# A change to a kernel

A Trainium2 kernel in raw Bass. Each change is traced through the code before it is run; then its result is given, and at the end why.

## The inputs

From the reference program:

~~~python
D_MODEL = 1024
BATCH = 1
SEQ = 512
DEPTH = 1
ATTN_HEADS = 8
HEAD_DIM = 64
ATTN_WIDTH = ATTN_HEADS * HEAD_DIM
IDX_HEADS = 8
IDX_DIM = 64
TOPK_MAX = 256
Q_BLOCK = 128
POOL_WINDOWS = (2, 4, 8, 16)
POOL_GROUPS = len(POOL_WINDOWS)
POOL_WIDTH = D_MODEL - ATTN_WIDTH
POOL_GROUP_DIM = POOL_WIDTH // POOL_GROUPS
REL_BUCKETS = 32
REL_MAX_DIST = 128
N_GROUPS = 4
EXPERTS_PER_GROUP = 8
N_EXPERTS = N_GROUPS * EXPERTS_PER_GROUP
TOP_K_INNER = 2
D_EXPERT = 256
LN_EPS = 1e-5
DEEPNORM_ALPHA = (2 * DEPTH) ** 0.25
DEEPNORM_BETA = (8 * DEPTH) ** -0.25
Q_OFF = 0
K_OFF = Q_OFF + ATTN_WIDTH
V_OFF = K_OFF + ATTN_WIDTH
IQ_OFF = V_OFF + ATTN_WIDTH
IK_OFF = IQ_OFF + IDX_HEADS * IDX_DIM
IW_OFF = IK_OFF + IDX_DIM
P_OFF = IW_OFF + IDX_HEADS
IN_WIDTH = P_OFF + POOL_WIDTH
kernel_name = 'hybrid_dsa_pool_hmoe_deepnorm'
_drawn_inputs = setup_inputs
def setup_inputs(seed: int = 0) -> dict:
    key = jax.random.key(seed)
    ks = jax.random.split(key, 17)
    nrm = lambda k, shape, s: jax.random.normal(k, shape, jnp.float32) * s
    col_scale = jnp.ones((IN_WIDTH,), jnp.float32).at[V_OFF:IQ_OFF].set(DEEPNORM_BETA)
    return {
        'x': nrm(ks[0], (BATCH, SEQ, D_MODEL), 1.0),
        'w_in': nrm(ks[1], (DEPTH, D_MODEL, IN_WIDTH), D_MODEL ** -0.5) * col_scale,
        'w_pool': nrm(ks[2], (DEPTH, POOL_GROUPS, POOL_GROUP_DIM, POOL_GROUP_DIM), POOL_GROUP_DIM ** -0.5),
        'pool_scale': 1.0 + nrm(ks[3], (DEPTH, POOL_WIDTH), 0.05),
        'w_out': nrm(ks[4], (DEPTH, D_MODEL, D_MODEL), D_MODEL ** -0.5) * DEEPNORM_BETA,
        'rel_bias': nrm(ks[5], (REL_BUCKETS, ATTN_HEADS), 0.5),
        'ln1_g': 1.0 + nrm(ks[6], (DEPTH, D_MODEL), 0.05),
        'ln1_b': nrm(ks[7], (DEPTH, D_MODEL), 0.02),
        'w_r1': nrm(ks[8], (DEPTH, D_MODEL, N_GROUPS), D_MODEL ** -0.5),
        'b_r1': nrm(ks[9], (DEPTH, N_GROUPS), 0.01),
        'w_r2': nrm(ks[10], (DEPTH, D_MODEL, N_EXPERTS), D_MODEL ** -0.5),
        'b_r2': nrm(ks[11], (DEPTH, N_EXPERTS), 0.01),
        'w_gate': nrm(ks[12], (DEPTH, N_EXPERTS, D_MODEL, D_EXPERT), D_MODEL ** -0.5),
        'w_up': nrm(ks[13], (DEPTH, N_EXPERTS, D_MODEL, D_EXPERT), D_MODEL ** -0.5),
        'w_down': nrm(ks[14], (DEPTH, N_EXPERTS, D_EXPERT, D_MODEL), D_EXPERT ** -0.5) * DEEPNORM_BETA,
        'ln2_g': 1.0 + nrm(ks[15], (DEPTH, D_MODEL), 0.05),
        'ln2_b': nrm(ks[16], (DEPTH, D_MODEL), 0.02),
    }
def setup_inputs(seed=0):
    import zlib
    import numpy as np
    out = dict(_drawn_inputs(seed))
    spreads = {}
    factors = {'pool_scale': 3.225, 'rel_bias': 2.778, 'b_r1': 29.891, 'b_r2': 8.0, 'ln2_b': 2.861}
    for name, (base, spread) in spreads.items():
        noise = np.random.default_rng([zlib.crc32(name.encode()), seed]).standard_normal(out[name].shape)
        drawn = base * np.exp(spread * noise) if base else spread * noise
        out[name] = __import__('jax').numpy.asarray(drawn.astype(out[name].dtype))
    for name, factor in factors.items():
        out[name] = (out[name] * factor).astype(out[name].dtype)
    return out
~~~

## The kernel

This version passes the check below. Parts that the changes do not touch are left out, as marked.

~~~python
import math
from contextlib import ExitStack
import numpy as np
import concourse.bass as bass
from concourse import mybir
F32 = mybir.dt.float32
F32R = mybir.dt.float32r
BF16 = mybir.dt.bfloat16
U32 = mybir.dt.uint32
I32 = mybir.dt.int32
ALU = mybir.AluOpType
ACT = mybir.ActivationFunctionType
AX = mybir.AxisListType
P = 128
SEQ = 512
D = 1024
NT = SEQ // P
KD = D // P
# ... lines 19 to 28 left out
IK_OFF = IQ_OFF + AW
IW_OFF = IK_OFF + HD
U_OFF = IW_OFF + HEADS
GROUPS = 4
PER_GROUP = 8
NE = GROUPS * PER_GROUP
DE = 256
ME = DE // P
CAP = 64
# ... lines 38 to 43 stand in the diff
BIG = 1e30
UNUSED = 4096
NONCAUSAL = -1e38
TAKEN = -3e38
TW = SEQ + P
SCALE = HD ** -0.5
def bucket_onehot():
    n = np.maximum(SEQ - 1 - np.arange(TW), 0)
    half = BUCKETS // 2
# ... lines 53 to 59 left out
def layer_kernel(nc, x, w_in, w_pool, pool_scale, w_out, rel_bias, ln1_g, ln1_b, w_r1, b_r1, w_r2, b_r2,
                 w_gate, w_up, w_down, ln2_g, ln2_b, onehot, headfix, out):
    ctx = ExitStack()
    with ctx:
        base = [(nc.sbuf_base + 63) // 64 * 64]
        KB = 1024
# ... lines 66 to 68 left out
        def at(name, offset, shape, dt=F32):
            return nc.alloc_sbuf_tensor_at(name, [P, *shape], dt, offset=base[0] + offset)
        SLOT = 3 * KD * DE * 4
        wgu, wd = [], []
        for j in range(SLOTS):
            wgu.append(at(f"wgu{j}", j * SLOT, [2, KD, DE]))
            wd.append(at(f"wd{j}", j * SLOT + 16 * KB, [ME, D]))
        o = SLOT
# ... lines 77 to 87 left out
        assert o <= 3 * SLOT + 7 * KB
# ... lines 89 to 92 left out
        assert o <= 4 * SLOT
        RB = KD * AW * 4
        ring = [at(f"ring{i}", 4 * SLOT + RB * i, [KD, AW]) for i in range(3)]
        ring_low = [at(f"ring_low{i}", 4 * SLOT + RB * i, [KD, AW], F32R) for i in range(3)]
        v_high = at("v_high", 4 * SLOT + 2 * RB, [KD, AW], F32R)
        wo = [at("wo0", 4 * SLOT + 2 * RB, [KD // 2, D]), at("wo1", 4 * SLOT, [KD // 2, D])]
        wo_low = [at("wo_low0", 4 * SLOT + 2 * RB, [KD // 2, D], F32R), at("wo_low1", 4 * SLOT, [KD // 2, D], F32R)]
        wo_high_at = [8 * KB, 12 * KB, 16 * KB, 20 * KB, 0, 4 * KB, 4 * SLOT + RB + 8 * KB, 4 * SLOT + RB + 12 * KB]
        wo_high = [at(f"wo_high{k}", wo_high_at[k], [D], F32R) for k in range(KD)]
        g1 = at("g1", 4 * SLOT + RB, [D])
        b1 = at("b1", 4 * SLOT + RB + 4 * KB, [D])
        yg = [[at(f"yg{t}_{c}", (2 * t + c) * 4 * KB, [D]) for c in range(2)] for t in range(NT)]
# ... lines 105 to 112 stand in the diff
        OSLOT = 4
        o = 6 * SLOT
        h = at("h", o, [NT, D])
        mix_low = at("mix_low", o, [NT, KD, P], F32R)
        o += 16 * KB
        xT_high = at("xT_high", o, [KD, SEQ], F32R)
        xT_low = at("xT_low", 8 * KB, [KD, SEQ], F32R)
        mix_high = at("mix_high", o, [KD, SEQ], F32R)
        xe = [at(f"xe{i}", o + 4 * KB * i, [D]) for i in range(2)]
        xeT = [at(f"xeT{i}", o + 8 * KB + 4 * KB * i, [KD, P]) for i in range(2)]
        o += 16 * KB
        wt_high = [at(f"wt_high{i}", o + 4 * KB * i, [KD, P], F32R) for i in range(2)]
# ... lines 125 to 131 stand in the diff
        relu = [at(f"relu{i}", o + 4 * KB + 2 * KB * i, [SEQ]) for i in range(4)]
# ... lines 133 to 138 stand in the diff
        hot_tok = at("hot_tok", o + 6 * KB, [NT, 2, NE])
        hot_rank = at("hot_rank", o + 7 * KB, [NT, 2, NE])
        at_rank = at("at_rank", o + 8 * KB, [NT, 2, CAP])
        iwT = at("iwT", o + 10 * KB, [SEQ])
        o += 12 * KB
        cursor = [o]
        def small(name, shape, dt=F32):
            n = int(np.prod(shape)) * (2 if dt == BF16 else 4)
            t = at(name, cursor[0], shape, dt)
            cursor[0] += (n + 31) // 32 * 32
            return t
        ident = small("ident", [P])
# ... lines 151 to 153 left out
        wpool_at = cursor[0]
# ... lines 155 to 160 left out
        wr = small("wr", [KD, GROUPS + NE])
        br = small("br", [GROUPS + NE])
# ... lines 163 to 173 left out
        iota_e = small("iota_e", [NE])
        gid = small("gid", [GROUPS, PER_GROUP])
        iota_r = small("iota_r", [CAP])
        gl = small("gl", [NT, 8])
        lf = small("lf", [NE])
# ... lines 179 to 185 left out
        lstf = small("lstf", [PAIRS])
        lsth = small("lsth", [PAIRS])
        row_from = small("row_from", [PAIRS], U32)
        row_to = small("row_to", [PAIRS], U32)
        zero = small("zero", [D // 4])
        rk = small("rk", [NT, 2])
        over = small("over", [NT, NE])
        over_e = small("over_e", [NT])
        pen = small("pen", [NE])
        hot = small("hot", [NT, 2, NE])
        hsum = small("hsum", [NT, NE])
        earlier = small("earlier", [NT + 1, NE])
        neg = small("neg", [NT, 2])
        zs = small("zs", [NT, 2])
# ... lines 200 to 208 stand in the diff
        brow = at("brow", 0, [TW])
        hot_c = at("hot_c", 4 * KB, [TW])
        assert base[0] + cursor[0] <= nc.sbuf_usable_end, (base[0] + cursor[0], nc.sbuf_usable_end)
        bank = [ctx.enter_context(nc.psum_tensor(f"bank{i}", [P, 512], F32)) for i in range(8)]
        y_dram = nc.dram_tensor("y_rows", (2 * SEQ, D), F32, kind="Internal").ap()
        h_dram = nc.dram_tensor("h_rows", (SEQ, D), F32, kind="Internal").ap()
        row_dram = nc.dram_tensor("bias_rows", (P, HEADS, TW), F32, kind="Internal")
        def sem(name):
            return ctx.enter_context(nc.semaphore(name))
# ... lines 218 to 278 left out
        place_ready = sem("place_ready")
        placeT_ps = sem("placeT_ps")
        placeT_ready = sem("placeT_ready")
        last_ps = sem("last_ps")
# ... lines 283 to 308 left out
        xeT_ps = sem("xeT_ps")
        xeT_act = sem("xeT_act")
        xeT_dve = sem("xeT_dve")
        gu_ps = sem("gu_ps")
        silu_ready = sem("silu_ready")
        act_ready = sem("act_ready")
        actT_ps = sem("actT_ps")
        actT_ready = sem("actT_ready")
# ... lines 317 to 323 stand in the diff
        count_ready = sem("count_ready")
        o_rowsT_ps = sem("o_rowsT_ps")
        o_rowsT_ready = sem("o_rowsT_ready")
        o_w_in = sem("o_w_in")
        o_gu_ps = sem("o_gu_ps")
        o_silu_ready = sem("o_silu_ready")
        o_act_ready = sem("o_act_ready")
        o_weight_ready = sem("o_weight_ready")
        o_y_ps = sem("o_y_ps")
        o_added = sem("o_added")
# ... lines 334 to 348 left out
        tile_no = {t: i for i, t in enumerate(tiles)}
# ... lines 350 to 354 left out
        def half_rows(n):
            return slice(CAP * n, CAP * n + CAP)
# ... lines 357 to 364 left out
        mixes = [8, 10, 12, 14]
        def split_of_wo(u):
            c = u // 2 - FIRST_SPLIT // 2
            return None if u % 2 or not 0 <= c < KD else (c // 2, slice(D // 2 * (c % 2), D // 2 * (c % 2) + D // 2))
        def qk_bank(u):
            return u % 2 if u < 20 else u % QKB
        EARLY_ROUNDS = 4
        FIRST_V = tile_no[(V, 0)]
# ... lines 373 to 379 stand in the diff
            win = w_in[0].rearrange("(k p) n -> p k n", p=P)
            xv = x[0].rearrange("(t p) d -> t p d", p=P)
            for t in range(NT):
                sp.dma_start(h[:, t, :], xv[t]).then_inc(x_in[t], 16)
                if t == 0:
                    sp.dma_start(wik[:, :, :], win[:, :, IK_OFF:U_OFF]).then_inc(wik_in, 16)
            for g in range(3):
                sp.dma_start(ring[ring_of[g]][:, :, :], win[:, :, group_cols[g]:group_cols[g] + AW]).then_inc(group_in[ring_of[g]], 16)
            sp.wait_ge(row_ready, 2)
            sp.dma_start(row_dram.ap().rearrange("c h j -> h c j"), brow[0:HEADS, :].unsqueeze(1).to_broadcast([HEADS, P, TW])).then_inc(row_out, 16)
# ... lines 390 to 412 left out
            def load_gate_up(e, j, loaded):
                for s, src in enumerate((w_gate, w_up)):
# ... lines 415 to 422 left out
            sp.dma_start(y_dram.rearrange("(p a) (b n) -> p (a b) n", p=P, n=D // 4),
                         zero[:, :].unsqueeze(1).to_broadcast([P, 2 * SEQ * 4 // P, D // 4])).then_inc(y_zeroed, 16)
            sp.wait_ge(attn_sb, NT)
            def load_x_again(t):
                for i in range(2):
                    sp.dma_start(x_again[t % 2][i][:, :], xv[t][:, D // 2 * i:D // 2 * (i + 1)]).then_inc(x_again_in[t % 2], 16)
# ... lines 429 to 447 left out
            def next_gate_up(p):
                sp.wait_ge(gu_ps, p + 1)
                for n in range(2):
                    j = PAIR_SLOTS[p % 3][n]
                    load_gate_up(2 * (p + 3) + n, j, gu_in_slot[j])
            def next_down(p):
                sp.wait_ge(y_ps, 2 * p + 2)
                for n in range(2):
                    j = PAIR_SLOTS[p % 3][n]
# ... lines 457 to 470 stand in the diff
                with sp.Fori(0, NE) as e:
# ... lines 472 to 481 stand in the diff
                sp.dma_start(ov[t], yg[t][1][:, :]).then_inc(out_stored, 16)
            sp.wait_ge(out_stored, 16 * NT)
        @block.gpsimd
        def _(pool):
            n = [0]
            def link(ins):
                n[0] += 1
                ins.then_inc(pool_chain, 1)
                pool.wait_ge(pool_chain, n[0])
            link(pool.memset(ident[:, :], 0.0))
            link(pool.affine_select(out=ident[:, :], in_=ident[:, :], compare_op=ALU.not_equal, fill=1.0, base=0,
# ... lines 493 to 500 left out
            for t, pat, b0, cm in ((iota_e, [[1, NE]], 0, 0), (iota_r, [[1, CAP]], 1, 0)):
# ... lines 502 to 513 left out
            def mix_group(g):
# ... lines 515 to 526 left out
                link(pool.tensor_scalar(src[:, PAD:], src[:, PAD:], 1.0 / w, 1.0, ALU.mult, ALU.mult))
                link(pool.tensor_tensor(src[:, PAD:PAD + PAD], src[:, PAD:PAD + PAD], hfix[:, g, :], ALU.mult))
# ... lines 529 to 561 left out
            for u in range(NU):
# ... lines 563 to 567 left out
                pool.tensor_scalar(p, p, rinv[:, u % 8:u % 8 + 1], 1.0, ALU.mult, ALU.mult).then_inc(prob_ready, 1)
# ... lines 569 to 574 left out
            for t in range(NT):
                pool.wait_ge(norm_ready, t + 1)
                pool.wait_ge(hT_ps, t + 1)
                link(pool.tensor_tensor(h[:, t, :], h[:, t, :], g1[:, :], ALU.mult))
# ... lines 579 to 584 left out
            pool.wait_ge(h_stored, 16 * NT)
            def gather(p):
                i = p % 2
                if p >= 2:
                    pool.wait_ge(xeT_ps, 2 * (p - 2) + 2)
                pool.indirect_dma_start(out=xe[i][:, :], out_offset=None, in_=h_dram,
                                        in_offset=bass.IndirectOffsetOnAxis(ap=row_from[:, p:p + 1], axis=0),
                                        bounds_check=SEQ - 1, oob_is_err=False).then_inc(gathered[i], 16)
            def store_y(p):
# ... lines 594 to 606 stand in the diff
        @block.scalar
        def _(act):
            act.dma_start(relb[0:BUCKETS, :], rel_bias).then_inc(onehot_in, 16)
            act.dma_start(hot_c[0:BUCKETS, :], onehot).then_inc(onehot_in, 16)
            def tile_high(i):
                if i < FIRST_V:
                    kind, m = tiles[i]
                    raw, high, low = tile_parts(i)
                    if kind == "ik":
# ... lines 616 to 618 left out
                    act.activation(high, raw, ACT.Copy).then_inc(wt_high_ready, 1)
            tile_high(0)
            for g in range(2 * NT):
                act.wait_ge(xT_ps, g + 1)
                k0 = 4 * (g % 2)
                act.activation(xT_high[:, k0:k0 + 4, P * (g // 2):P * (g // 2) + P], bank[g % 2][:, :].rearrange("p (k t) -> p k t", k=4),
                               ACT.Copy).then_inc(xT_high_ready, 1)
            tile_high(1)
            for item in front:
                if item[0] == "tile":
# ... lines 629 to 631 left out
                    if kind == "ik":
                        act.activation(ikT[0:HD, :], bank[2][0:HD, :], ACT.Copy)
                        act.activation(ikT[HD:P, :], bank[2][0:HD, :], ACT.Copy)
                        act.activation(iwT[0:HEADS, :], bank[2][HD:HD + HEADS, :], ACT.Copy).then_inc(proj_sb, 1)
# ... lines 636 to 639 left out
                    act.activation(dst, bank[2 + i % 2][:, :], ACT.Copy).then_inc(proj_sb, 1)
                    tile_high(i + 2)
                    if (kind, m) == (V, 1):
                        act.wait_ge(wo_in[1], 16)
                        act.wait_ge(row_out, 16)
                        for k in range(KD // 2, KD - 2):
                            act.activation(wo_high[k][:, :], wo[1][:, k - KD // 2, :], ACT.Copy).then_inc(wo_high_ready, 1)
                    if (kind, m) == (K, NA - 1):
                        act.wait_ge(group_in[ring_of[V]], 32)
                        for c in range(4):
                            act.activation(v_high[:, 2 * c:2 * c + 2, :], ring[ring_of[V]][:, 2 * c:2 * c + 2, :], ACT.Copy).then_inc(v_high_ready, 1)
# ... lines 651 to 657 left out
            for u in range(NU + PV_LAG):
                if 0 <= u - T_LAG < NU:
# ... lines 660 to 664 left out
                    act.activation(pT[w % 2][:, 0:keys(b)], bank[4 + w % 2][:, 0:keys(b)], ACT.Copy).then_inc(pT_ready, 1)
# ... lines 666 to 673 left out
                if u >= PV_LAG and units[u - PV_LAG][1] == HEADS - 1:
                    b = units[u - PV_LAG][0]
                    act.wait_ge(pv_ps, u - PV_LAG + 1)
                    act.activation(mix_high[:, 0:NA, P * b:P * b + P], bank[6 + b % 2][:, :].rearrange("p (m t) -> p m t", m=NA),
                                   ACT.Copy).then_inc(attn_high, 1)
                if u in (4, 8):
                    i = LATE + u // 4 - 1
                    act.wait_ge(proj_ps, i + 1)
                    act.activation(v_sb[:, tiles[i][1], :], bank[2 + i % 2][:, :], ACT.Copy).then_inc(proj_sb, 1)
                if u - 1 in mixes:
                    g = mixes.index(u - 1)
                    act.wait_ge(mixed_ps, g + 1)
                    act.activation(mix_high[:, NA + g, :], bank[3 - g % 2][:, :], ACT.Copy, scale=pscale[:, g:g + 1]).then_inc(mixed_high, 1)
                if u in (9, 11):
                    k = KD - 2 + (u - 9) // 2
                    act.activation(wo_high[k][:, :], wo[1][:, k - KD // 2, :], ACT.Copy).then_inc(wo_high_ready, 1)
                if split_of_wo(u):
                    k, cols = split_of_wo(u)
                    act.wait_ge(wo_in[0], 16)
                    act.activation(wo_high[k][:, cols], wo[0][:, k, cols], ACT.Copy).then_inc(wo_high_ready, 1)
# ... lines 694 to 711 left out
            def rows_out(p):
# ... lines 713 to 716 left out
                act.activation(xeT[i][:, 0:4, :], bank[0][:, :].rearrange("p (k t) -> p k t", k=4), ACT.Copy).then_inc(xeT_act, 1)
            def silu(p):
                i = p % 2
                act.wait_ge(gu_ps, p + 1)
                if p >= 2:
                    act.wait_ge(act_ready, p - 1)
                act.activation(sil[i][:, :], bank[2 + i][:, 0:DE], ACT.Silu).then_inc(silu_ready, 1)
            def act_out(p):
                i = p % 2
                act.wait_ge(actT_ps, p + 1)
                if p >= 2:
                    act.wait_ge(y_ps, 2 * (p - 2) + 2)
# ... lines 729 to 737 stand in the diff
                act.activation(zs[:, t, 1:2], em8[:, t, 1:2], ACT.Exp, bias=neg[:, t, 1:2]).then_inc(gate_exp, 1)
            act.activation(probe[:, :], ones[:, 0:1], ACT.Silu)
            act.wait_ge(h_stored, 16 * NT)
            act.wait_ge(hT_ps, NT)
            rows_out(0)
# ... lines 743 to 752 stand in the diff
            with act.If(act.value_load(mosti[0:1, 0:1], min_val=0, max_val=SEQ) > CAP):
                for t in range(NT):
                    for k in range(2):
                        act.wait_ge(o_rowsT_ps, 2 * t + k + 1)
                        act.activation(o_rowsT[:, 4 * k:4 * k + 4, P * t:P * t + P], bank[k][:, :].rearrange("p (k t) -> p k t", k=4),
                                       ACT.Copy).then_inc(o_rowsT_ready, 1)
                with act.Fori(0, NE) as e:
                    act.wait_ge(o_gu_ps, e + 1)
# ... lines 761 to 768 stand in the diff
            for t in range(NT):
                act.wait_ge(mean_ready, t + 1)
                act.activation(square[:, :], h[:, t, :], ACT.Square, bias=neg_mean[:, t:t + 1], accum_out=square_sum[:, t:t + 1]).then_inc(act_chain, 1)
                act.wait_ge(act_chain, t + 1)
                act.activation(std2[:, t:t + 1], square_sum[:, t:t + 1], ACT.Sqrt, bias=eps_t[:, 0:1], scale=1.0 / D).then_inc(std2_ready, 1)
        @block.vector
        def _(dve):
            n = [0]
            def link(ins):
                n[0] += 1
                ins.then_inc(dve_chain, 1)
                dve.wait_ge(dve_chain, n[0])
# ... lines 781 to 786 left out
            for i, bk in enumerate((4, 7)):
                dve.tensor_scalar(brow[0:HEADS, TW // 2 * i:TW // 2 * (i + 1)], bank[bk][0:HEADS, 0:TW // 2], 1.0 / SCALE, None,
                                  ALU.mult).then_inc(row_ready, 1)
            dve.wait_ge(iw_ps, 1)
            link(dve.tensor_scalar(iw[:, :, :], bank[0][:, 0:NT * HEADS].rearrange("p (t j) -> p t j", t=NT), HEADS ** -0.5, None, ALU.mult))
# ... lines 792 to 795 left out
            def mark_kept(b):
                link(dve.tensor_scalar(keep[b][:, :], score[:, 0:keys(b)], TAKEN / 2, -BIG, ALU.is_gt, ALU.mult))
                dve.sem_inc(keep_ready, 1)
            for b in range(1, NT):
                s_b = score[:, 0:keys(b)]
                for j in range(HEADS):
# ... lines 802 to 804 left out
                    if j == 0:
                        ins = dve.tensor_scalar(s_b, r, iw[:, b, 0:1], None, ALU.mult)
                    else:
                        ins = dve.scalar_tensor_tensor(out=s_b, in0=r, scalar=iw[:, b, j:j + 1], in1=s_b, op0=ALU.mult, op1=ALU.add)
# ... lines 809 to 829 left out
            for u in range(NU + PV_LAG):
# ... lines 831 to 849 left out
                if u - 2 in mixes:
                    g = mixes.index(u - 2)
                    dve.wait_ge(mixed_high, g + 1)
                    dve.scalar_tensor_tensor(out=mix_low[:, :, NA + g, :], in0=bank[3 - g % 2][:, :].rearrange("p (t c) -> p t c", t=NT),
                                             scalar=pscale[:, g:g + 1], in1=mix_high[:, NA + g, :].bitcast(F32).rearrange("p (t c) -> p t c", t=NT),
                                             op0=ALU.mult, op1=ALU.subtract).then_inc(mixed_sb, 1)
# ... lines 856 to 878 left out
            def factors(k):
# ... lines 880 to 883 left out
                dve.tensor_scalar(nmr[:, :], mv[:, 0:1], rstd[:, 0:1], -1.0, ALU.mult, ALU.mult).then_inc(scale_ready, 1)
            def transposed_h(t):
# ... lines 886 to 888 left out
                for k in range(KD // 2, KD):
                    ins = dve.tensor_scalar(hT[t % 2][:, k, :], bank[5][:, P * (k - KD // 2):P * (k - KD // 2) + P],
                                            gT[:, k:k + 1], bT[:, k:k + 1], ALU.mult, ALU.add)
                ins.then_inc(hT_ready_dve, 1)
            def route(t):
                dve.wait_ge(router_ps, t + 1)
                ps = bank[6 + t % 2][:, 0:GROUPS + NE]
# ... lines 896 to 901 left out
                link(dve.tensor_scalar(pen[:, :], gid[:, :, :].rearrange("p g e -> p (g e)"), gidx[:, 0:1], -BIG, ALU.not_equal, ALU.mult))
# ... lines 903 to 906 left out
                link(dve.tensor_tensor(hot[:, t, :, :], iota_e[:, :].unsqueeze(1).to_broadcast([P, 2, NE]),
                                       eidx[:, t, :].unsqueeze(2).to_broadcast([P, 2, NE]), ALU.is_equal))
                link(dve.tensor_tensor(hsum[:, t, :], hot[:, t, 0, :], hot[:, t, 1, :], ALU.add))
# ... lines 910 to 912 left out
                dve.tensor_tensor(hot_tok[:, t, :, :], hot[:, t, :, :], tok[:, t, :].unsqueeze(2).to_broadcast([P, 2, NE]),
                                  ALU.mult).then_inc(hot_tok_ready, 1)
                link(dve.tensor_scalar(neg[:, t, 0:1], gm8[:, 0:1], -1.0, None, ALU.mult))
                link(dve.tensor_scalar(neg[:, t, 1:2], em8[:, t, 0:1], -1.0, None, ALU.mult))
# ... lines 917 to 919 left out
            for t in range(NT):
# ... lines 921 to 924 left out
                for i in range(2):
                    hv = h[:, t, 512 * i:512 * i + 512]
                    link(dve.scalar_tensor_tensor(out=hv, in0=x_again[t % 2][i][:, :], scalar=ALPHA, in1=bank[(2 if t % 2 == 0 else 0) + i][:, :],
                                                  op0=ALU.mult, op1=ALU.add))
# ... lines 929 to 933 left out
            def place(t0, t1, ps):
                ranks_ps = ps.rearrange("p (t e) -> p t e", e=NE)
                for c in range(2):
                    ins = dve.scalar_tensor_tensor(out=hot_rank[:, t0:t1, c, :], in0=ranks_ps, scalar=1.0, in1=hot[:, t0:t1, c, :],
                                                   op0=ALU.add, op1=ALU.mult)
                link(ins)
                link(dve.tensor_reduce(out=rk[:, t0:t1, :], in_=hot_rank[:, t0:t1, :, :], axis=AX.X, op=ALU.add))
                for t in range(t0, t1):
                    ins = dve.tensor_tensor(at_rank[:, t, :, :], iota_r[:, :].unsqueeze(1).to_broadcast([P, 2, CAP]),
                                            rk[:, t, :].unsqueeze(2).to_broadcast([P, 2, CAP]), ALU.is_equal)
# ... lines 944 to 947 left out
            place(0, NT - 1, bank[3][:, 0:NE * (NT - 1)])
# ... lines 949 to 951 left out
            place(NT - 1, NT, bank[0][:, 0:NE])
            dve.wait_ge(list_ps, 1)
            link(dve.tensor_scalar(lstf[:, :], bank[2][:, 0:PAIRS], float(UNUSED), None, ALU.add))
            link(dve.tensor_scalar(lsth[:, :], lstf[:, :], float(SEQ), -float(SEQ), ALU.is_ge, ALU.mult))
            dve.tensor_tensor(row_from[:, :], lstf[:, :], lsth[:, :], ALU.add).then_inc(list_ready, 1)
            dve.tensor_copy(row_to[:, :], lstf[:, :]).then_inc(row_to_ready, 1)
            def gated(p):
                i = p % 2
                dve.wait_ge(silu_ready, p + 1)
                if p >= 2:
                    dve.wait_ge(actT_ps, p - 1)
# ... lines 963 to 971 stand in the diff
                if p >= 2:
                    dve.wait_ge(gu_ps, p - 1)
                dve.tensor_copy(xeT[i][:, 4:8, :], bank[1][:, :].rearrange("p (k t) -> p k t", k=4)).then_inc(xeT_dve, 1)
            rows_out(0)
            rows_out(1)
            dve.wait_ge(count_ps, 1)
            link(dve.max(m8[:, :], bank[3][:, 0:NE]))
            dve.tensor_copy(mosti[:, :], m8[:, 0:1]).then_inc(count_ready, 1)
            dve.wait_ge(gate_exp, NT)
            link(dve.tensor_scalar(wt[:, :, 0], zs[:, :, 1], 1.0, ALPHA, ALU.add, ALU.mult))
            link(dve.tensor_tensor(wt[:, :, 0], wt[:, :, 0], zs[:, :, 0], ALU.mult))
# ... lines 983 to 1002 stand in the diff
                for t in range(NT):
                    dve.tensor_scalar(scr[:, :], hot[:, t, 0, :], wt[:, t, 0:1], None, ALU.mult).then_inc(o_chain, 1)
                    dve.wait_ge(o_chain, 3 * t + 1)
                    dve.scalar_tensor_tensor(out=scr[:, :], in0=hot[:, t, 1, :], scalar=wt[:, t, 1:2], in1=scr[:, :],
                                             op0=ALU.mult, op1=ALU.add).then_inc(o_chain, 1)
                    dve.wait_ge(o_chain, 3 * t + 2)
                    dve.scalar_tensor_tensor(out=over[:, t, :], in0=rank1[:, t, :], scalar=float(CAP), in1=scr[:, :],
                                             op0=ALU.is_gt, op1=ALU.mult).then_inc(o_chain, 1)
                    dve.wait_ge(o_chain, 3 * t + 3)
                dve.sem_inc(o_added, 1)
                dve.sem_inc(o_act_ready, 1)
                with dve.Fori(0, NE) as e:
                    dve.wait_ge(o_added, e * NT + 1)
# ... lines 1016 to 1018 left out
                    for m in range(ME):
                        ins = dve.tensor_tensor(o_act[:, m, :], bank[2 + m][:, :], o_sil[:, m, :], ALU.mult)
                    ins.then_inc(o_act_ready, 1)
                    dve.wait_ge(o_weight_ready, e + 1)
                    for t in range(NT):
                        dve.wait_ge(o_y_ps, e * NT + t + 2)
                        for c in range(2):
                            hv = h[:, t, 512 * c:512 * c + 512]
                            ins = dve.scalar_tensor_tensor(out=hv, in0=bank[4 + 2 * (t % 2) + c][:, :], scalar=over_e[:, t:t + 1], in1=hv,
                                                           op0=ALU.mult, op1=ALU.add)
                        ins.then_inc(o_added, 1)
            def add_stored(t):
                dve.wait_ge(y_gathered[t], 32)
                for c in range(2):
                    link(dve.scalar_tensor_tensor(out=h[:, t, :], in0=yg[t][c][:, :], scalar=wt[:, t, c:c + 1], in1=h[:, t, :],
                                                  op0=ALU.mult, op1=ALU.add))
            def add_last(t):
                for c in range(2):
                    dve.wait_ge(last_ps, 2 * t + c + 1)
                    hv = h[:, t, 512 * c:512 * c + 512]
                    link(dve.tensor_tensor_reduce(out=hv, in0=bank[LAST_BANKS[t][c]][:, :], in1=hv, scale=1.0, scalar=0.0,
                                                  op0=ALU.add, op1=ALU.add, accum_out=row_sum[:, t, c:c + 1]))
                link(dve.tensor_scalar(neg_mean[:, t:t + 1], row_sum[:, t, 0:1], row_sum[:, t, 1:2], -1.0 / D, ALU.add, ALU.mult))
                dve.sem_inc(mean_ready, 1)
                link(dve.scalar_tensor_tensor(out=yg[t][0][:, :], in0=h[:, t, :], scalar=neg_mean[:, t:t + 1], in1=g2[:, :],
                                              op0=ALU.add, op1=ALU.mult))
            def finish(t):
                dve.wait_ge(std2_ready, t + 1)
                link(dve.reciprocal(rstd2[:, t:t + 1], std2[:, t:t + 1]))
                dve.scalar_tensor_tensor(out=yg[t][1][:, :], in0=yg[t][0][:, :], scalar=rstd2[:, t:t + 1], in1=b2[:, :],
                                         op0=ALU.mult, op1=ALU.add).then_inc(out_ready, 1)
            add_stored(0)
            gated(LAST)
            add_stored(1)
            add_stored(2)
            y_out(LAST)
# ... lines 1055 to 1062 left out
        def _(pe):
            pe.wait_ge(consts_ready, 1)
            for g in range(2 * NT):
# ... lines 1066 to 1070 left out
                for k in range(4):
                    ins = pe.transpose(bank[g % 2][:, P * k:P * k + P], h[:, t, P * (k0 + k):P * (k0 + k) + P], ident[:, :])
                ins.then_inc(xT_ps, 1)
            pe.wait_ge(onehot_in, 32)
            for i, bk in enumerate((4, 7)):
# ... lines 1076 to 1087 left out
            for item in front:
                if item[0] == "tile":
# ... lines 1090 to 1098 left out
                    for s, (w_part, xT_part) in enumerate((("high", xT_high), ("high", xT_low), ("low", xT_high))):
# ... lines 1100 to 1114 left out
                elif item[0] == "iw":
                    pe.wait_ge(proj_sb, 1)
                    for t in range(NT):
                        ins = pe.transpose(bank[0][:, HEADS * t:HEADS * t + HEADS], iwT[0:HEADS, P * t:P * t + P], ident[0:HEADS, 0:HEADS])
# ... lines 1119 to 1141 left out
            for u in range(NU + PV_LAG):
# ... lines 1143 to 1154 left out
                if 0 <= u - T_LAG < NU:
# ... lines 1156 to 1160 left out
                    for k in range(b + 1):
                        ins = pe.transpose(bank[4 + w % 2][:, P * k:P * k + P], lg[w % LG][:, P * k:P * k + P], ident[:, :])
# ... lines 1163 to 1177 left out
            def transpose_h(t):
# ... lines 1179 to 1182 left out
                for k in range(KD):
                    ins = pe.transpose(bank[4 + k // 4][:, P * (k % 4):P * (k % 4) + P], h[:, t, P * k:P * k + P], ident[:, :])
                ins.then_inc(hT_ps, 1)
            def router(t):
# ... lines 1187 to 1190 left out
                for k in range(KD):
                    ins = pe.matmul(bank[6 + t % 2][:, 0:GROUPS + NE], hT[t % 2][:, k, :], wr[:, k, :], start=k == 0, stop=k == KD - 1)
                ins.then_inc(router_ps, 1)
            for t in range(NT):
                if t >= 2:
                    pe.wait_ge(res_ready, t - 1)
                for i in range(2):
                    for k in range(KD):
# ... lines 1199 to 1203 left out
                        for s, (lhsT, rhs) in enumerate(parts):
# ... lines 1205 to 1212 left out
            def lists(t0, t1):
                for t in range(t0, t1):
                    for c in range(2):
                        for n in range(2):
                            ins = pe.matmul(bank[2][half_rows(n), 0:PAIRS], at_rank[:, t, c, :], hot_tok[:, t, c, :].rearrange("s (p n) -> s n p", n=2)[:, n, :],
# ... lines 1218 to 1222 left out
            ranks(0, NT - 1, bank[3][:, 0:NE * (NT - 1)]).then_inc(rank_ps, 1)
# ... lines 1224 to 1227 left out
            ranks(NT - 1, NT, bank[0][:, 0:NE]).then_inc(rank_ps, 1)
            pe.wait_ge(earlier_ready, NT)
            pe.matmul(bank[3][:, 0:NE], ones[:, :], earlier[:, NT, :], start=True, stop=True).then_inc(count_ps, 1)
# ... lines 1231 to 1233 left out
            def rows(p):
# ... lines 1235 to 1240 left out
                for k in range(KD):
                    ins = pe.transpose(bank[k // 4][:, P * (k % 4):P * (k % 4) + P], xv[:, k, :], ident[:, :])
# ... lines 1243 to 1255 left out
            def transpose_act(p):
# ... lines 1257 to 1261 left out
                for m in range(ME):
                    ins = pe.transpose(bank[6 + i][:, P * m:P * m + P], av[:, m, :], ident[:, :])
                ins.then_inc(actT_ps, 1)
            def down(p):
                i = p % 2
                for j in PAIR_SLOTS[p % 3]:
                    pe.wait_ge(down_in_slot[j], 16 * (p // 3) + 16)
                pe.wait_ge(actT_ready, p + 1)
                for c in range(2):
                    if p:
                        pe.wait_ge((y_lo, y_hi)[c], p)
                    for m in range(ME):
                        for n in range(2):
                            ins = pe.matmul(bank[4 + c][half_rows(n), :], actT[i][:, m, half_rows(n)], wd[PAIR_SLOTS[p % 3][n]][:, m, 512 * c:512 * c + 512],
                                            start=m == 0, stop=m == ME - 1)
                    ins.then_inc(y_ps, 1)
            rows(0)
# ... lines 1279 to 1288 stand in the diff
            with pe.If(pe.value_load(mosti[0:1, 0:1], min_val=0, max_val=SEQ) > CAP):
                pe.wait_ge(y_lo, LAST)
                pe.wait_ge(y_hi, LAST)
                pe.wait_ge(xeT_act, PAIRS)
                pe.wait_ge(xeT_dve, PAIRS)
                for t in range(NT):
                    for k in range(2):
                        if t:
                            pe.wait_ge(o_rowsT_ready, 2 * t + k - 1)
                        for q in range(4):
                            ins = pe.transpose(bank[k][:, P * q:P * q + P], h[:, t, :].rearrange("p (c k) -> p k c", k=KD)[:, 4 * k + q, :], ident[:, :])
# ... lines 1300 to 1302 left out
                with pe.Fori(0, NE) as e:
                    pe.wait_ge(o_w_in, e * 48 + 48)
                    pe.wait_ge(o_act_ready, e + 1)
                    pe.wait_ge(o_added, e * NT + 1)
                    for s in range(2):
                        for m in range(ME):
                            for k in range(KD):
                                ins = pe.matmul(bank[2 * s + m][:, :], wgu[OSLOT][:, s, k, :].rearrange("q (p m) -> q m p", m=ME)[:, m, :], o_rowsT[:, k, :], start=k == 0, stop=k == KD - 1)
                    ins.then_inc(o_gu_ps, 1)
                    pe.wait_ge(o_act_ready, e + 2)
                    for t in range(NT):
                        if t >= 2:
                            pe.wait_ge(o_added, e * NT + t)
                        for c in range(2):
                            for m in range(ME):
# ... lines 1318 to 1337 stand in the diff
    import numpy as _np
    import concourse.bacc as _bacc
    from concourse import mybir as _mybir
    from concourse.bass_utils import run_bass_kernel_spmd as _run
    nc = _bacc.Bacc("TRN2", target_bir_lowering=False, num_devices=1)
    arrays, args = {}, []
    given = {name: inputs[name] for name in _INS}
    given["onehot"] = bucket_onehot()
    given["headfix"] = head_counts()
# ... lines 1347 to 1350 left out
    args.append(nc.dram_tensor("out_0_dram", (1, SEQ, D), _mybir.dt.float32, kind="ExternalOutput").ap())
# ... lines 1352 to 1354 left out
~~~

## The check

Each version is built for the chip and then run in the instruction-level simulator with its race detector on. The run must end, and the outputs must be finite and agree with the reference within bounds. A version can fail by a data race, a semaphore race, a deadlock, NaN or inf, wrong values, a read of memory that it has not written, or a refusal by the build. The simulator fills memory that was never written with NaN and refuses most reads of bytes that still belong to an earlier tile. The race detector takes semaphore waits and drains, with what follows from them, as order. Queue order serves between TensorE's matmuls and transposes, except in the row-tile case below; on another engine it does not order a compute instruction's write after an earlier compute instruction's read, whatever the distance. It also counts as data races, when nothing orders them, two engines on one PSUM bank and 32-partition quadrant, reads included; two matmuls from different row tiles of one tiling mode into one bank and quadrant; and two Pool instructions in which different Q7 cores both read or both write the same 16 partitions, the cores being counted from each operand's start partition. A wait on an engine's compute instruction covers its earlier compute instructions. Most reads of SBUF or PSUM bytes last written under another tensor's name are refused, padding included.

## Change 1, to the kernel above

~~~diff
--- before.py
+++ after.py
@@ -38,6 +38,8 @@
 SLOTS = 6
 PAIRS = NE // 2
 LAST = PAIRS - 1
+KEPT = 2
+STORED = PAIRS - KEPT
 PAIR_SLOTS = ((2, 3), (1, 0), (4, 5))
 EPS = 1e-5
 ALPHA = 2.0 ** 0.25
@@ -105,8 +107,6 @@
         g2 = at("g2", SLOT + 8 * KB, [D])
         b2 = at("b2", SLOT + 12 * KB, [D])
         square = at("square", SLOT + 16 * KB, [D])
-        place_w = at("place_w", SLOT + 20 * KB, [NT, 2, CAP])
-        placeT = at("placeT", SLOT + 22 * KB, [NT, P])
         o_rowsT = at("o_rowsT", 5 * SLOT, [KD, SEQ])
         o_sil = at("o_sil", 5 * SLOT + 16 * KB, [ME, SEQ])
         o_act = at("o_act", 5 * SLOT + 20 * KB, [ME, SEQ])
@@ -125,7 +125,8 @@
         ptmp = [at(f"ptmp{i}", o + 2176 * i, [PAD + SEQ]) for i in range(2)]
         lg += [at(f"lg{3 + i}", o + 2 * KB * i, [SEQ]) for i in range(4)]
         hT = [at(f"hT{i}", o + 4 * KB * i, [KD, P]) for i in range(2)]
-        ye = at("ye", o, [D])
+        ye = [at(f"ye{i}", o + 4 * KB * i, [D]) for i in range(2)]
+        place_w = at("place_w", o + 4 * KB, [KEPT, NT, 2, CAP])
         o += 8 * KB
         ikT = at("ikT", o, [SEQ])
         score = at("score", o + 2 * KB, [SEQ])
@@ -133,6 +134,7 @@
         bm = [at(f"bm{i}", o + 4 * KB + 2 * KB * i, [SEQ]) for i in range(4)]
         x_again = [[at("x_again0_0", o, [D // 2]), at("x_again0_1", o + 2 * KB, [D // 2])],
                    [at("x_again1_0", o + 4 * KB, [D // 2]), at("x_again1_1", o + 10 * KB, [D // 2])]]
+        placeT = at("placeT", o, [KEPT, NT, P])
         sil = [at(f"sil{i}", o + 4 * KB + KB * i, [DE]) for i in range(2)]
         act_row = [at(f"act_row{i}", o + 6 * KB + KB * i, [DE]) for i in range(2)]
         actT = [at(f"actT{i}", o + 8 * KB + KB * i, [ME, P]) for i in range(2)]
@@ -200,9 +202,9 @@
         ex = small("ex", [NT, 4])
         wt = small("wt", [NT, 2])
         eps_t = small("eps_t", [1])
-        last_rank, last_wt = at("last_rank", wpool_at, [2, NT, 2]), at("last_wt", wpool_at + 64, [2, NT, 2])
-        row_sum, neg_mean = at("row_sum", wpool_at + 128, [NT, 2]), at("neg_mean", wpool_at + 160, [NT])
-        square_sum, std2, rstd2 = [at(name, wpool_at + 192 + 32 * i, [NT]) for i, name in enumerate(("square_sum", "std2", "rstd2"))]
+        last_rank, last_wt = at("last_rank", wpool_at, [2, NT, 2 * KEPT]), at("last_wt", wpool_at + 128, [2, NT, 2 * KEPT])
+        row_sum, neg_mean = at("row_sum", wpool_at + 256, [NT, 2]), at("neg_mean", wpool_at + 288, [NT])
+        square_sum, std2, rstd2 = [at(name, wpool_at + 320 + 32 * i, [NT]) for i, name in enumerate(("square_sum", "std2", "rstd2"))]
         rank1 = small("rank1", [NT, NE])
         scr = small("scr", [NE])
         mosti = small("mosti", [1], I32)
@@ -317,7 +319,7 @@
         y_ps = sem("y_ps")
         y_lo = sem("y_lo")
         y_hi = sem("y_hi")
-        y_stored = sem("y_stored")
+        y_stored = [sem(f"y_stored{i}") for i in range(2)]
         y_gathered = [sem(f"y_gathered{t}") for t in range(NT)]
         out_stored = sem("out_stored")
         count_ps = sem("count_ps")
@@ -373,7 +375,7 @@
         def half(hh):
             return slice(HD * (hh % 2), HD * (hh % 2) + HD)
         SMALLS = 8 + NA
-        LAST_BANKS = ((0, 1), (2, 3), (6, 7), (4, 5))
+        LAST_BANKS = ((0, 1), (2, 6), (3, 7), (4, 5))
         block = ctx.enter_context(nc.Block())
         @block.sync
         def _(sp):
@@ -457,14 +459,17 @@
                     load_down(2 * (p + 3) + n, j, down_in_slot[j])
             next_gate_up(0)
             for p in range(PAIRS - 4):
-                if p + 1 < PAIRS - 4:
-                    next_gate_up(p + 1)
                 next_down(p)
-            next_gate_up(PAIRS - 4)
+                next_gate_up(p + 1)
             next_down(PAIRS - 4)
             sp.wait_ge(y_ps, 2 * (LAST - 1))
             sp.dma_start(g2[:, :], ln2_g[0].partition_broadcast(P)).then_inc(ln2_in, 16)
             sp.dma_start(b2[:, :], ln2_b[0].partition_broadcast(P)).then_inc(ln2_in, 16)
+            for i in range(2):
+                sp.wait_ge(y_stored[i], 16 * (STORED // 2))
+            for t in range(NT):
+                for c in range(2):
+                    sp.dma_start(yg[t][c][:, :], y_dram[SEQ * c + P * t:SEQ * c + P * t + P, :]).then_inc(y_gathered[t], 16)
             sp.wait_ge(y_ps, 2 * LAST)
             sp.wait_ge(count_ready, 1)
             with sp.If(sp.value_load(mosti[0:1, 0:1], min_val=0, max_val=SEQ) > CAP):
@@ -472,10 +477,6 @@
                     sp.wait_ge(o_y_ps, e * NT + 1)
                     load_gate_up(e, OSLOT, o_w_in)
                     load_down(e, OSLOT, o_w_in)
-            sp.wait_ge(y_stored, 16 * LAST)
-            for t in range(NT):
-                for c in range(2):
-                    sp.dma_start(yg[t][c][:, :], y_dram[SEQ * c + P * t:SEQ * c + P * t + P, :]).then_inc(y_gathered[t], 16)
             ov = out[0].rearrange("(t p) d -> t p d", p=P)
             for t in range(NT):
                 sp.wait_ge(out_ready, t + 1)
@@ -594,13 +595,13 @@
                 pool.wait_ge(y_lo, p + 1)
                 pool.wait_ge(y_hi, p + 1)
                 pool.indirect_dma_start(out=y_dram, out_offset=bass.IndirectOffsetOnAxis(ap=row_to[:, p:p + 1], axis=0),
-                                        in_=ye[:, :], in_offset=None,
-                                        bounds_check=2 * SEQ - 1, oob_is_err=False).then_inc(y_stored, 16)
+                                        in_=ye[p % 2][:, :], in_offset=None,
+                                        bounds_check=2 * SEQ - 1, oob_is_err=False).then_inc(y_stored[p % 2], 16)
             for p in range(3):
                 gather(p)
             pool.wait_ge(row_to_ready, 1)
             pool.wait_ge(y_zeroed, 16)
-            for p in range(LAST):
+            for p in range(STORED):
                 if p + 3 < PAIRS:
                     gather(p + 3)
                 store_y(p)
@@ -729,9 +730,9 @@
                 act.activation(actT[i][:, :, :], bank[6 + i][:, 0:ME * P].rearrange("p (m t) -> p m t", m=ME), ACT.Copy).then_inc(actT_ready, 1)
             def y_out(p):
                 act.wait_ge(y_ps, 2 * p + 2)
-                if p:
-                    act.wait_ge(y_stored, 16 * p)
-                act.activation(ye[:, 512:], bank[5][:, :], ACT.Copy).then_inc(y_hi, 1)
+                if p >= 2:
+                    act.wait_ge(y_stored[p % 2], 16 * (p // 2))
+                act.activation(ye[p % 2][:, 512:], bank[5][:, :], ACT.Copy).then_inc(y_hi, 1)
             for t in range(NT):
                 act.wait_ge(top_ready, t + 1)
                 act.activation(ex[:, t, :], gl[:, t, 0:GROUPS], ACT.Exp, bias=neg[:, t, 0:1], accum_out=zs[:, t, 0:1])
@@ -743,10 +744,13 @@
             rows_out(1)
             silu(0)
             act_out(0)
+            for q in range(KEPT):
+                act.wait_ge(placeT_ps, q + 1)
+                act.activation(placeT[:, q, :, :], bank[4 + q][:, :].rearrange("p (t s) -> p t s", t=NT), ACT.Copy).then_inc(placeT_ready, 1)
             for p in range(LAST - 1):
                 rows_out(p + 2)
+                y_out(p)
                 silu(p + 1)
-                y_out(p)
                 act_out(p + 1)
             y_out(LAST - 1)
             act.wait_ge(count_ready, 1)
@@ -761,8 +765,6 @@
                     act.wait_ge(o_act_ready, e + 1)
                     for m in range(ME):
                         act.activation(o_sil[:, m, :], bank[m][:, :], ACT.Silu).then_inc(o_silu_ready, 1)
-            act.wait_ge(placeT_ps, 1)
-            act.activation(placeT[:, :, :], bank[0][:, :].rearrange("p (t s) -> p t s", t=NT), ACT.Copy).then_inc(placeT_ready, 1)
             silu(LAST)
             act_out(LAST)
             y_out(LAST)
@@ -963,9 +965,9 @@
                 dve.tensor_tensor(act_row[i][:, :], bank[2 + i][:, DE:2 * DE], sil[i][:, :], ALU.mult).then_inc(act_ready, 1)
             def y_out(p):
                 dve.wait_ge(y_ps, 2 * p + 1)
-                if p:
-                    dve.wait_ge(y_stored, 16 * p)
-                dve.tensor_copy(ye[:, 0:512], bank[4][:, :]).then_inc(y_lo, 1)
+                if p >= 2:
+                    dve.wait_ge(y_stored[p % 2], 16 * (p // 2))
+                dve.tensor_copy(ye[p % 2][:, 0:512], bank[4][:, :]).then_inc(y_lo, 1)
             def rows_out(p):
                 i = p % 2
                 dve.wait_ge(xeT_ps, 2 * p + 2)
@@ -983,20 +985,21 @@
             link(dve.reciprocal(wt[:, :, 0], wt[:, :, 0]))
             link(dve.tensor_tensor(wt[:, :, 1], wt[:, :, 0], zs[:, :, 1], ALU.mult))
             for c in range(2):
-                link(dve.tensor_tensor(last_rank[:, c, :, :], hot[:, :, c, NE - 2:NE], rk[:, :, c:c + 1].to_broadcast([P, NT, 2]), ALU.mult))
-                link(dve.tensor_tensor(last_wt[:, c, :, :], hot[:, :, c, NE - 2:NE], wt[:, :, c:c + 1].to_broadcast([P, NT, 2]), ALU.mult))
+                link(dve.tensor_tensor(last_rank[:, c, :, :], hot[:, :, c, 2 * STORED:NE], rk[:, :, c:c + 1].to_broadcast([P, NT, 2 * KEPT]), ALU.mult))
+                link(dve.tensor_tensor(last_wt[:, c, :, :], hot[:, :, c, 2 * STORED:NE], wt[:, :, c:c + 1].to_broadcast([P, NT, 2 * KEPT]), ALU.mult))
             link(dve.tensor_tensor(last_rank[:, 0, :, :], last_rank[:, 0, :, :], last_rank[:, 1, :, :], ALU.add))
             link(dve.tensor_tensor(last_wt[:, 0, :, :], last_wt[:, 0, :, :], last_wt[:, 1, :, :], ALU.add))
             gated(0)
+            for q in range(KEPT):
+                for t in range(NT):
+                    for e in range(2):
+                        ins = dve.tensor_scalar(place_w[:, q, t, e, :], iota_r[:, :], last_rank[:, 0, t, 2 * q + e:2 * q + e + 1],
+                                                last_wt[:, 0, t, 2 * q + e:2 * q + e + 1], ALU.is_equal, ALU.mult)
+                ins.then_inc(place_ready, 1)
             for p in range(LAST - 1):
                 rows_out(p + 2)
+                y_out(p)
                 gated(p + 1)
-                y_out(p)
-            for t in range(NT):
-                for e in range(2):
-                    ins = dve.tensor_scalar(place_w[:, t, e, :], iota_r[:, :], last_rank[:, 0, t, e:e + 1], last_wt[:, 0, t, e:e + 1],
-                                            ALU.is_equal, ALU.mult)
-            ins.then_inc(place_ready, 1)
             y_out(LAST - 1)
             with dve.If(dve.value_load(mosti[0:1, 0:1], min_val=0, max_val=SEQ) > CAP):
                 dve.wait_ge(rank1_ready, 2)
@@ -1279,10 +1282,16 @@
             gate_up(0)
             rows(1)
             transpose_act(0)
+            for q in range(KEPT):
+                pe.wait_ge(place_ready, q + 1)
+                for t in range(NT):
+                    ins = pe.transpose(bank[4 + q][:, P * t:P * t + P], place_w[:, q, t, :, :].rearrange("p n s -> p (n s)"), ident[:, :])
+                ins.then_inc(placeT_ps, 1)
+            pe.wait_ge(placeT_ready, KEPT)
             for p in range(LAST - 1):
                 rows(p + 2)
+                down(p)
                 gate_up(p + 1)
-                down(p)
                 transpose_act(p + 1)
             down(LAST - 1)
             pe.wait_ge(count_ready, 1)
@@ -1318,20 +1327,26 @@
                                 ins = pe.matmul(bank[4 + 2 * (t % 2) + c][:, :], o_act[:, m, P * t:P * t + P], wd[OSLOT][:, m, 512 * c:512 * c + 512],
                                                 start=m == 0, stop=m == ME - 1)
                         ins.then_inc(o_y_ps, 1)
+                pe.wait_ge(o_added, NE * NT + 1)
+            def place_rows(t, p):
+                for c in range(2):
+                    pe.wait_ge((y_lo, y_hi)[c], p + 1)
+                    ins = pe.matmul(bank[LAST_BANKS[t][c]][:, :], placeT[:, p - STORED, t, :], ye[p % 2][:, 512 * c:512 * c + 512],
+                                    start=p == STORED, stop=p == LAST)
+                    if p == LAST:
+                        ins.then_inc(last_ps, 1)
             pe.wait_ge(xeT_act, PAIRS)
             pe.wait_ge(xeT_dve, PAIRS)
-            pe.wait_ge(place_ready, 1)
-            for t in range(NT):
-                ins = pe.transpose(bank[0][:, P * t:P * t + P], place_w[:, t, :, :].rearrange("p n s -> p (n s)"), ident[:, :])
-            ins.then_inc(placeT_ps, 1)
+            for t in range(2):
+                place_rows(t, STORED)
             gate_up(LAST)
             transpose_act(LAST)
             down(LAST)
-            pe.wait_ge(placeT_ready, 1)
-            for t in range(NT):
-                for c in range(2):
-                    pe.wait_ge((y_lo, y_hi)[c], PAIRS)
-                    pe.matmul(bank[LAST_BANKS[t][c]][:, :], placeT[:, t, :], ye[:, 512 * c:512 * c + 512], start=True, stop=True).then_inc(last_ps, 1)
+            for t in range(2):
+                place_rows(t, LAST)
+            for t in range(2, NT):
+                place_rows(t, STORED)
+                place_rows(t, LAST)
 _INS = ['x', 'w_in', 'w_pool', 'pool_scale', 'w_out', 'rel_bias', 'ln1_g', 'ln1_b', 'w_r1', 'b_r1', 'w_r2', 'b_r2',
         'w_gate', 'w_up', 'w_down', 'ln2_g', 'ln2_b']
 def kernel(**inputs):
~~~

### Trace

1. Hunks in order.
- Constants: `KEPT = 2`, `STORED = 14`.
- `place_w` and `placeT` leave slot 1.
- `ye` becomes `ye0`/`ye1`. `place_w` ([2,4,2,64], 4096 B) takes the bytes of `ye1`.
- `placeT` ([2,4,128], 4096 B) goes at `o` of the ikT/score region.
- `last_rank`/`last_wt` grow to 128 B each, and the small tensors after them move.
- `y_stored` becomes two semaphores.
- `LAST_BANKS` becomes (0,1),(2,6),(3,7),(4,5).
- SP: the prefetch order changes, and the yg loads move ahead of the If.
- Pool stores 14 pairs with a per-parity semaphore.
- ACT: `y_out` waits change, the placeT copy moves to the front, and `y_out(p)` comes before `silu(p+1)`.
- DVE: matching changes, with place_w built before the loop.
- PE: placeT transposes into banks 4 and 5 before the loop, and down comes before gate_up.
- PE also gains an `o_added` wait in the If and `place_rows`, which accumulates pairs 14 and 15.

2. SBUF bytes of `place_w`. They were `hT1`, last read by PE in router(3). DVE's `route(3)` waits `router_ps` 4 before writing place_w. `ye1` is first written by y_out(1), which waits `y_ps` 3 (DVE) and 4 (ACT). down(1) stands after the place_w transposes on PE, and a wait on it covers them. The names are consistent too: DVE writes each of the 16 blocks of place_w before PE reads it, and both halves of ye1 are written before any read.

3. `placeT` covers `o` to `o+4KB`: ikT, score, x_again0_0 and x_again0_1. `sil` starts at `o+4KB`, and hot_tok and act_row lie higher. DVE's residual code reads x_again0 before its place_w code. ACT writes placeT after `placeT_ps`, which follows `place_ready`. The order holds transitively, and nothing printed writes there later.

4. wpool bytes: last_rank 0–127, last_wt 128–255, row_sum 256–287, neg_mean 288–303, then 320, 352 and 384, ending at 400. None of these overlap each other. wpool's own declaration lies in omitted lines. Four groups of 128 columns at 4 B would be 2 KiB. The pool projection finished long before, through `mixed_ps`/`mixed_high`.

5. Shapes. `hot[:, :, c, 28:32]` is [P,4,4], matching the broadcast rk and wt. For q and e, column 2q+e is expert 28+2q+e. place_w (e,s) transposes to partition 64e+s, which is the layout `down` writes with `half_rows(n)`. iota_r is 1..64 and a masked rank is 0, so a token not routed to the expert gives 0. Pair 14 goes unstored and its y_dram rows remain zero from `y_zeroed`, so it is counted once.

6. Early banks 4 and 5. Do the new transposes overwrite live data? Their last tenants are the h transposes, read by ACT (bank 4) and DVE (bank 5) into hT. router(3) consumed hT, and `place_ready` comes from DVE after route(3). ACT copies bank 4 while PE fills bank 5, so the banks are separate. down(0) overwrites bank 4 only after `pe.wait_ge(placeT_ready, KEPT)`.

7. Is there a deadlock at the start?
- PE: transpose_act(0) needs gated(0), and the placeT transposes need place_ready.
- DVE gated(0) needs silu(0), and place_w follows with no PE wait.
- ACT act_out(0) follows transpose_act(0), then comes the copy. No cycle.

Loop p=0: PE runs rows(2), down(0), gate_up(1), transpose_act(1). ACT runs rows_out(2), y_out(0), silu(1), act_out(1). DVE runs rows_out(2), y_out(0), gated(1). Each consumer order matches PE's. rows_out(2) waits gu_ps 1, already given.

Middle p=6: rows_out(8) waits gu_ps 7, from gate_up(6) of the trip before. y_out(6) waits y_stored[0] ≥ 48, i.e. stores 0, 2 and 4. Pool reaches store 4 after gather(7), which waits xeT_ps 12 (rows(5)). rows(8) needs gather(8), issued in Pool trip 5 after store_y(4), hence y_out(4). All are in the past. act_out(7) waits y_ps 12, down(5).

Last p=13: rows(15), down(13), gate_up(14), transpose_act(14), then down(14).

8. SP order: next_down(p) waits y_ps 2p+2, then next_gate_up(p+1) waits gu_ps p+2. PE finishes down(p) before gate_up(p+1). Pair 4's weights depend on gate_up(1), three trips ahead. The final calls reach pair 15 exactly, with next_gate_up(12) at p=11 and next_down(12). Per-slot DMA order is unchanged.

9. y_stored counts. Parity 0 has stores 0,2,…,12, which is 7; parity 1 has 1,…,13, also 7. SP waits 112 on each. y_out(14) waits 112 on [0] and y_out(15) waits 112 on [1]. Can two stores on one semaphore mix? Store p+2 needs y_lo p+3, whose y_out(p+2) waited for store p in full. That closes both the count and the overwrite of ye.

10. Stores p and p+1 may now be in flight together into y_dram. The destinations are (token, choice) rows, unique per expert list. Unused entries hold 4096, above `2*SEQ - 1`, and are dropped. The bytes are therefore disjoint. Only a detector that charged the whole tensor to a scatter would object, and nothing printed shows that it does.

11. yg loads cover 0–32 KB: slot 0 and the first 8 KB of slot 1. Pairs 13, 14 and 15 use slots (1,0), (4,5) and (2,3). SP's `y_ps` 28 means down(13) is done, and with it gate_up(13). g2 at SLOT+8KB starts where yg ends. The overflow branch uses slots 4 and 5 after y_ps 30.

12. Late banks. `place_rows(0..1, 14)` opens groups in 0, 1, 2 and 6.
- Banks 0 and 1: `xeT_act`/`xeT_dve` 16 cover the readers.
- Bank 2: gate_up(14)'s readers are silu(14) and gated(14), both covered by the act_ready that transpose_act(14) must have to read its row.
- Bank 6: act_out(14) precedes down(14) through actT_ready 15.

gate_up(15) uses bank 3, transpose_act(15) bank 7 and down(15) banks 4 and 5, so no open group is cleared. By the Trainium skill's PSUM page, a start clears only its own bank.

13. Suspicion: place_rows(3, 14) waits only y_lo 15 before overwriting bank 4, which holds down(15)'s result. The earlier `place_rows(0, LAST)` waits y_lo and y_hi 16 on the same PE queue, so y_out(15) has read both banks. For t=2, bank 3 was freed by gated(15) and bank 7 by act_out(15), both before down(15).

14. last_ps increments only at p=15, in the order t, c: 1 to 8, matching `2 * t + c + 1`. Operands are fp32 placeT [128×128] and ye [128×512], one bank each. ye0 keeps pair 14, since no later y_out has even parity.

15. Are there NaNs in unused rows of ye0? Every xe row already passes through transposes against the identity in the passing code. Pair 14 uses the same gathers.

16. Overflow branch: could place_rows write bank 6 while DVE still reads t=3's result? The new wait is `NE * NT + 1` = 129. DVE gives 1 + 32·4 = 129, so it is met exactly. Banks 0 and 1 were read by ACT before o_act_ready. SP's y_stored wait needs only y_out(13), given before any If.

17. DVE's end: add_stored(0) needs yg, which SP loads without waiting for pair 15. gated(15) then feeds PE, with no cycle. The riskiest new accesses are bank 4 in place_rows(3), closed by the y_lo 16 wait, and the overlapping scatters, closed by distinct rows. No fault was found, so the forecast is a pass.

Verdict before the run: it passes the check (chance of passing: 85 in 100).

### Result

The version passed the check. It also gave the right result on a Trainium2 chip.

## Why change 1 passed

A near version failed with a semaphore race:

~~~text
SemaphoreRace: DVE (I-2562) waits for semaphore $220 y_stored >= 208, which can be met by Pool (I-883) (incremented it to 208) and also by Pool (I-888) (incremented it to 224): on hardware the wait may pass after either.
~~~

From that version to this one:

~~~diff
--- before.py
+++ after.py
@@ -320,5 +320,5 @@
         y_lo = sem("y_lo")
         y_hi = sem("y_hi")
-        y_stored = sem("y_stored")
+        y_stored = [sem(f"y_stored{i}") for i in range(2)]
         y_gathered = [sem(f"y_gathered{t}") for t in range(NT)]
         out_stored = sem("out_stored")
@@ -466,5 +466,6 @@
             sp.dma_start(g2[:, :], ln2_g[0].partition_broadcast(P)).then_inc(ln2_in, 16)
             sp.dma_start(b2[:, :], ln2_b[0].partition_broadcast(P)).then_inc(ln2_in, 16)
-            sp.wait_ge(y_stored, 16 * STORED)
+            for i in range(2):
+                sp.wait_ge(y_stored[i], 16 * (STORED // 2))
             for t in range(NT):
                 for c in range(2):
@@ -596,5 +597,5 @@
                 pool.indirect_dma_start(out=y_dram, out_offset=bass.IndirectOffsetOnAxis(ap=row_to[:, p:p + 1], axis=0),
                                         in_=ye[p % 2][:, :], in_offset=None,
-                                        bounds_check=2 * SEQ - 1, oob_is_err=False).then_inc(y_stored, 16)
+                                        bounds_check=2 * SEQ - 1, oob_is_err=False).then_inc(y_stored[p % 2], 16)
             for p in range(3):
                 gather(p)
@@ -731,5 +732,5 @@
                 act.wait_ge(y_ps, 2 * p + 2)
                 if p >= 2:
-                    act.wait_ge(y_stored, 16 * (p - 1))
+                    act.wait_ge(y_stored[p % 2], 16 * (p // 2))
                 act.activation(ye[p % 2][:, 512:], bank[5][:, :], ACT.Copy).then_inc(y_hi, 1)
             for t in range(NT):
@@ -966,5 +967,5 @@
                 dve.wait_ge(y_ps, 2 * p + 1)
                 if p >= 2:
-                    dve.wait_ge(y_stored, 16 * (p - 1))
+                    dve.wait_ge(y_stored[p % 2], 16 * (p // 2))
                 dve.tensor_copy(ye[p % 2][:, 0:512], bank[4][:, :]).then_inc(y_lo, 1)
             def rows_out(p):
@@ -1327,4 +1328,5 @@
                                                 start=m == 0, stop=m == ME - 1)
                         ins.then_inc(o_y_ps, 1)
+                pe.wait_ge(o_added, NE * NT + 1)
             def place_rows(t, p):
                 for c in range(2):
~~~

The riskiest point is the reuse of `ye[p % 2]`. With two buffers, store p+1 may be in flight while `y_out(p+2)` waits for store p.

The near version kept one `y_stored` and waited `16 * (p - 1)`. The message's 208 is 16·13, so p = 14: DVE needs stores 0 to 12 complete before it overwrites `ye0`. Store 13 needs only `y_lo` and `y_hi` at 14, which `y_out(13)` gives, so its increment to 224 is ordered neither after that wait nor after store 12's increment, which the wait counts.

The rule comes from the message, and the Trainium skill's DMA page agrees: two DMAs in flight on one semaphore can fill each other's count, each bringing 16 separate +1 writes. On a chip the near version could overwrite `ye0` while store 12 still reads it (not run there).

Here `.then_inc(y_stored[p % 2], 16)` and `wait_ge(y_stored[p % 2], 16 * (p // 2))` give parity 0 stores 0, 2, …, 12, and 16·7 = 112 at p = 14. Store p+2 needs `y_lo` and `y_hi` at p+3, given only after both engines waited for store p. So at most one store per semaphore is in flight. SP waits 112 on each before it reads `y_dram`.

The trace in hindsight. The forecast was right. Step 9 decided it: "Can two stores on one semaphore mix?" is the near version's fault, and its counts of 7 and 7 stores and 112 recount correctly. Step 16's 129 is 1 + 32·4. Step 10 left a doubt about overlapping scatters into `y_dram`; the pass shows that the detector raised nothing there, and the chip result was right. Steps 4, 10 and 15 rested partly on left-out lines: the pool projection's waits, the encoding of the lists, and the contents of unused `xe` rows. Step 17 named bank 4 and the scatters as riskiest, though the near version's run points to the `ye` store semaphore.

To carry over. When a staging buffer for DMA stores is doubled so that two stores can be in flight, and a wait counts one of them while the other may be in flight, check that each buffer has its own completion semaphore, and that the next store on it cannot be issued before the earlier count has been waited for.
